# A change to a kernel

A Trainium2 kernel in Tile. Each change is traced through the code before it is run; then its result is given, and at the end why.

## The inputs

From the reference program:

~~~python
D_MODEL = 1024
BATCH = 1
SEQ = 512
DEPTH = 1
CTX_LEN = 256
GRID_W = 64
N_HEADS = 8
HEAD_DIM = 64
V_DIM = 2 * HEAD_DIM
QK_WIDTH = N_HEADS * 2 * HEAD_DIM
ATTN_WIDTH = N_HEADS * V_DIM
POOL_WINDOWS = (2, 4, 8, 16)
POOL_GROUPS = len(POOL_WINDOWS)
POOL_GROUP_DIM = 128
POOL_WIDTH = POOL_GROUPS * POOL_GROUP_DIM
N_BRANCH = 2
D_FF = 2816
ROPE_BASE = 10000.0
ROPE_AXIS_DIM = HEAD_DIM // 2
Q_BLOCK = 128
N_MOD = 9
EPS = 1e-6
Q_OFF = 0
K_OFF = Q_OFF + QK_WIDTH
V_OFF = K_OFF + QK_WIDTH
P_OFF = V_OFF + ATTN_WIDTH
G_OFF = P_OFF + POOL_WIDTH
IN_COLS = G_OFF + N_BRANCH * D_MODEL
kernel_name = "hybrid_diffattn_pool_macaron_dit"
_drawn_inputs = setup_inputs
def setup_inputs(seed: int = 0) -> dict:
    key = jax.random.key(seed)
    ks = jax.random.split(key, 21)
    def nrm(k, shape, s):
        return jax.random.normal(k, shape, jnp.float32) * s
    return {
        "x": nrm(ks[0], (BATCH, SEQ, D_MODEL), 1.0),
        "c": nrm(ks[1], (BATCH, D_MODEL), 1.0),
        "ctx": nrm(ks[2], (BATCH, CTX_LEN, D_MODEL), 1.0),
        "c_ctx": nrm(ks[3], (D_MODEL,), 1.0),
        "w_mod": nrm(ks[4], (DEPTH, D_MODEL, N_MOD * D_MODEL), 0.5 * D_MODEL ** -0.5),
        "b_mod": nrm(ks[5], (DEPTH, N_MOD * D_MODEL), 0.01),
        "g_norm": 1.0 + nrm(ks[6], (DEPTH, 3, D_MODEL), 0.02),
        "w_ffn_gu": nrm(ks[7], (DEPTH, 2, D_MODEL, 2 * D_FF), D_MODEL ** -0.5),
        "w_ffn_down": nrm(ks[8], (DEPTH, 2, D_FF, D_MODEL), D_FF ** -0.5),
        "w_in": nrm(ks[9], (DEPTH, D_MODEL, IN_COLS), D_MODEL ** -0.5),
        "lambda_q1": nrm(ks[10], (DEPTH, HEAD_DIM), 0.1),
        "lambda_k1": nrm(ks[11], (DEPTH, HEAD_DIM), 0.1),
        "lambda_q2": nrm(ks[12], (DEPTH, HEAD_DIM), 0.1),
        "lambda_k2": nrm(ks[13], (DEPTH, HEAD_DIM), 0.1),
        "g_subln": 1.0 + nrm(ks[14], (DEPTH, V_DIM), 0.02),
        "w_pool": nrm(ks[15], (DEPTH, POOL_GROUPS, POOL_GROUP_DIM, POOL_GROUP_DIM), POOL_GROUP_DIM ** -0.5),
        "pool_scale": 1.0 + nrm(ks[16], (DEPTH, POOL_WIDTH), 0.02),
        "w_branch_attn": nrm(ks[17], (DEPTH, ATTN_WIDTH, D_MODEL), ATTN_WIDTH ** -0.5),
        "w_branch_pool": nrm(ks[18], (DEPTH, POOL_WIDTH, D_MODEL), POOL_WIDTH ** -0.5),
        "w_out": nrm(ks[19], (DEPTH, D_MODEL, D_MODEL), D_MODEL ** -0.5),
        "g_final": 1.0 + nrm(ks[20], (D_MODEL,), 0.02),
    }
def setup_inputs(seed=0):
    import zlib
    import numpy as np
    out = dict(_drawn_inputs(seed))
    spreads = {}
    factors = {'b_mod': 5.408,
     'g_norm': 8.0,
     'lambda_q1': 200.0,
     'lambda_k1': 2.924,
     'lambda_q2': 50.704,
     'lambda_k2': 26.168,
     'g_subln': 200.0,
     'pool_scale': 69.341,
     'g_final': 27.467}
    for name, (base, spread) in spreads.items():
        noise = np.random.default_rng([zlib.crc32(name.encode()), seed]).standard_normal(out[name].shape)
        drawn = base * np.exp(spread * noise) if base else spread * noise
        out[name] = jnp.asarray(drawn.astype(out[name].dtype))
    for name, factor in factors.items():
        out[name] = (out[name] * factor).astype(out[name].dtype)
    return out
~~~

## The kernel

This version passes the check below.

~~~python
from collections import deque
from contextlib import ExitStack
import numpy as np
import concourse.bass as bass
import concourse.tile as tile
from concourse import mybir
from concourse._compat import with_exitstack
F32 = mybir.dt.float32
F32R = mybir.dt.float32r
AF = mybir.ActivationFunctionType
ALU = mybir.AluOpType
AX = mybir.AxisListType
PSUM = bass.MemoryType.PSUM
P = 128
D = 1024
KT = D // P
SEQ = 512
CTX = 256
KEYS = SEQ + CTX
FF = 2816
NJ = FF // P
HEADS = 8
WINDOWS = (2, 4, 8, 16)
GRID_W = 64
EPS = 1e-6
OUT_SCALE = 0.8
CHUNKS = (4, 4, 4, 4, 2, 4)
PARTS = 4
FILL_0, FILL_A, FILL_B = 3.9, 2.6, 2.6
Q_COL, K_COL, V_COL, U_COL, G_COL = 0, 1024, 2048, 3072, 3584
V_W = U_COL - V_COL
def shape_constants():
    t = np.arange(SEQ)
    row, col = t // GRID_W, t % GRID_W
    half = 16
    freqs = np.float32(10000.0) ** (-np.arange(half, dtype=np.float32) / np.float32(half))
    cs = np.zeros((2, P, SEQ), np.float32)
    for d in range(P):
        pos = row if (d % 64) < 32 else col
        ang = pos.astype(np.float32) * freqs[d % 16]
        cs[0, d] = np.cos(ang)
        cs[1, d] = np.sin(ang) * np.float32(-1.0 if d % 32 < 16 else 1.0)
    edge = np.zeros((len(WINDOWS), 16), np.float32)
    for g, w in enumerate(WINDOWS):
        lo = np.clip(t - w // 2, 0, SEQ)
        hi = np.clip(t + w - w // 2, 0, SEQ)
        r = np.float32(w) / (hi - lo).astype(np.float32)
        edge[g] = np.concatenate([r[:8], r[-8:]])
    edge = np.ascontiguousarray(np.broadcast_to(edge, (P,) + edge.shape))
    return {"rope": np.ascontiguousarray(cs.transpose(1, 0, 2)), "edge": edge,
            "ident": np.eye(P, dtype=np.float32)}
class Filler:
    def __init__(self):
        self.queue = deque()
        self.debt = 0.0
    def add(self, gen):
        self.queue.append(gen)
    def run(self, us):
        us += self.debt
        while us > 0 and self.queue:
            try:
                us -= next(self.queue[0])
            except StopIteration:
                self.queue.popleft()
        self.debt = us if self.queue else 0.0
    def finish(self, gen):
        while gen in self.queue:
            for _ in self.queue[0]:
                pass
            self.queue.popleft()
        self.debt = 0.0
@with_exitstack
def tile_layer(ctx: ExitStack, tc: tile.TileContext, a: dict, out: bass.AP):
    nc = tc.nc
    pool = lambda name, stack=ctx, **kw: stack.enter_context(
        tc.tile_pool(name=name, reuse_waits="tile", **kw))
    cst = pool("cst", bufs=1)
    wts = pool("wts", bufs=4)
    tmp = pool("tmp", bufs=8)
    hp = pool("hp", bufs=1)
    xo = pool("xo", bufs=1)
    dr = ctx.enter_context(tc.tile_pool(name="dr", bufs=1, space=bass.MemoryType.DRAM))
    LAT, CX = 0, 1
    def f32(ap):
        return ap.bitcast(F32)
    def scratch(n=512):
        t = tmp.tile([P, 512], F32, name="tmp")
        return t[:, 0:n]
    def split(hi, lo, src, lo_engine=None):
        nc.scalar.activation(out=hi, in_=src, func=AF.Copy)
        (lo_engine or nc.vector).tensor_tensor(out=lo, in0=src, in1=f32(hi), op=ALU.subtract)
    def weights(src, lo_engine=None):
        _, k, n = src.shape
        raw = wts.tile([P, 1024], F32, name="w_raw", bufs=3)
        hi = wts.tile([P, 1024], F32R, name="w_hi")
        lo = wts.tile([P, 1024], F32R, name="w_lo")
        v = lambda t: t[:, 0:k * n].rearrange("p (k n) -> p k n", n=n)
        nc.sync.dma_start(out=v(raw), in_=src)
        split(hi[:, 0:k * n], lo[:, 0:k * n], raw[:, 0:k * n], lo_engine)
        return v(hi), v(lo)
    def mm3(outs, wh, wl, acts, start, stop):
        for o, (ah, al) in zip(outs, acts):
            nc.tensor.matmul(out=o, lhsT=wh, rhs=ah, start=start, stop=False)
            nc.tensor.matmul(out=o, lhsT=wh, rhs=al, start=False, stop=False)
        for o, (ah, al) in zip(outs, acts):
            nc.tensor.matmul(out=o, lhsT=wl, rhs=ah, start=False, stop=stop)
        return sum(o.shape[-1] for o in outs) * 3 / 2400.0
    ident = cst.tile([P, P], F32, name="ident")
    c_col, bm_col, gn_col, gf_col, pscale_col, sub_col, NV = 0, 16, 88, 112, 120, 124, 125
    vecs = cst.tile([P, NV], F32, name="vecs")
    nc.sync.dma_start(out=vecs, in_=a["vecs"])
    vec = lambda c: vecs[:, c:c + 1]
    ones = cst.tile([P, P], F32, name="ones")
    nc.vector.memset(ones, 1.0)
    mean_w = cst.tile([P, P], F32, name="mean_w")
    nc.vector.memset(mean_w, 1.0 / D)
    eps = cst.tile([P, 1], F32, name="eps")
    nc.vector.memset(eps, EPS)
    eps_o = cst.tile([P, 1], F32, name="eps_o")
    nc.vector.memset(eps_o, EPS * 2.0 ** -16)
    cond = cst.tile([P, KT, 32], F32, name="cond")
    nc.vector.memset(cond, 0.0)
    dummy = cst.tile([P, 1], F32, name="dummy")
    psum_stack = ExitStack()
    psum = {"ring": pool("ps_a", psum_stack, bufs=7, space=PSUM)}
    ps_m = pool("ps_m", psum_stack, bufs=1, space=PSUM)
    def bank(n=512):
        t = psum["ring"].tile([P, 512], F32, name="ps")
        return t[:, 0:n]
    def table(func, after):
        nc.scalar.activation(out=dummy, in_=after[:, 0:1], func=func, scale=0.0, bias=eps)
    table(AF.Silu, eps)
    for s in range(2):
        nc.scalar.activation(out=cond[:, :, s], in_=vecs[:, c_col + 8 * s:c_col + 8 * s + 8], func=AF.Silu)
    gsub = cst.tile([P, 1], F32, name="gsub")
    nc.vector.tensor_scalar(out=gsub, in0=vec(sub_col), scalar1=OUT_SCALE * 2.0 ** -8, scalar2=None, op0=ALU.mult)
    edge = cst.tile([P, 4, 16], F32, name="edge")
    nlam = cst.tile([P, 1], F32, name="nlam")
    def lambdas():
        lrow = scratch(256).rearrange("p (a b) -> p a b", b=64)
        nc.sync.dma_start(out=lrow, in_=a["lams"].broadcast_to([P, 4, 64]))
        lp = scratch(128).rearrange("p (a b) -> p a b", b=64)
        nc.vector.tensor_tensor(out=lp, in0=lrow[:, 0::2, :], in1=lrow[:, 1::2, :], op=ALU.mult)
        ls = cst.tile([P, 2], F32, name="ls")
        nc.vector.tensor_reduce(out=ls, in_=lp, axis=AX.X, op=ALU.add)
        nc.scalar.activation(out=ls, in_=ls, func=AF.Exp)
        nc.vector.tensor_tensor(out=nlam, in0=ls[:, 1:2], in1=ls[:, 0:1], op=ALU.subtract)
        nc.vector.tensor_scalar(out=nlam, in0=nlam, scalar1=-0.2, scalar2=None, op0=ALU.add)
    mods = cst.tile([P, 72, 2], F32, name="mods")
    class StartMods:
        def __init__(self, part):
            self.part, self.tiles = part, {}
        def load(self, kt):
            wm = sw.tile([P, 2, 4, W0], F32, name="wm")
            nc.sync.dma_start(out=wm, in_=a["wm0"][self.part][:, kt:kt + 2].rearrange("p k h (l w) -> p k (h l) w", w=W0))
            for q in range(2):
                self.tiles[kt + q] = wm[:, q]
        def step(self, kt):
            if kt == 0:
                self.acc = ps_m.tile([P, 512], F32, name="acc")
            for j in range(4):
                nc.tensor.matmul(out=self.acc[32 * j:32 * j + 32, 0:W0], lhsT=cond[:, kt, :],
                                 rhs=self.tiles[kt][:, j, :], start=(kt == 0), stop=(kt == KT - 1))
        def finish(self):
            row = scratch(W0)
            nc.vector.tensor_copy(out=row, in_=self.acc[:, 0:W0])
            tp = bank(P)
            nc.tensor.transpose(out=tp, in_=row, identity=ident)
            b0 = 2 * self.part
            nc.vector.tensor_tensor(
                out=mods[:, 0:2 * KT].rearrange("p (h b) s -> p h b s", h=2)[:, :, b0:b0 + 2, :],
                in0=tp.rearrange("p (h l c) -> p h l c", h=2, l=2)[:, :, :, 0:2],
                in1=vecs[:, bm_col:bm_col + 2 * KT].rearrange("p (h b) -> p h b", h=2)[:, :, b0:b0 + 2]
                .unsqueeze(3).broadcast_to([P, 2, 2, 2]), op=ALU.add)
    class Mod:
        def __init__(self, i, pool_, streams, after=None):
            self.i, self.pool, self.streams, self.after = i, pool_, streams, after
        def step(self, kt):
            if kt % 2 == 0:
                self.wm = self.pool.tile([P, 2, D], F32, name="wm")
                if self.after is not None:
                    nc.gpsimd.tensor_copy(out=self.wm[:, 0, 0:1], in_=self.after)
                nc.gpsimd.dma_start(out=self.wm, in_=a["wm"][self.i - 2, kt // 2])
            if kt == 0:
                self.acc = [self.pool.tile([P, D], F32, name="macc", bufs=3) for _ in self.streams]
            for s, acc in zip(self.streams, self.acc):
                wm, c = self.wm[:, kt % 2], cond[:, kt, s:s + 1]
                if kt:
                    nc.vector.scalar_tensor_tensor(out=acc, in0=wm, scalar=c, in1=acc, op0=ALU.mult, op1=ALU.add)
                else:
                    nc.vector.tensor_scalar(out=acc, in0=wm, scalar1=c, scalar2=None, op0=ALU.mult)
        def finish(self):
            n, w = len(self.streams), D // 4
            ps = ps_m.tile([P, 512], F32, name="acc")[:, 0:n * w]
            for s in range(n):
                for j in range(4):
                    nc.tensor.matmul(out=ps[32 * j:32 * j + 32, s * w:(s + 1) * w], lhsT=ones[:, 0:32],
                                     rhs=self.acc[s][:, j * w:(j + 1) * w], start=True, stop=True)
            row = scratch(n * w)
            nc.scalar.activation(out=row, in_=ps, func=AF.Copy)
            tp = bank(n * 8)
            for c in range(2 * n):
                nc.tensor.matmul(out=tp[:, 4 * c:4 * c + 4], lhsT=row[:, c * P:(c + 1) * P], rhs=ident[:, 0::32],
                                 start=True, stop=True)
            b = slice(8 * self.i, 8 * self.i + 8)
            for s in range(n):
                nc.vector.tensor_tensor(
                    out=mods[:, b, s].rearrange("p (l c) -> p l c", c=2),
                    in0=tp[:, 8 * s:8 * s + 8].rearrange("p (c l) -> p l c", c=2),
                    in1=vecs[:, bm_col:][:, b].rearrange("p (l c) -> p l c", c=2), op=ALU.add)
    def mod(i, kt, s):
        return mods[:, 8 * i + kt, s:s + 1]
    def scale_vec(i, norm, kts=range(KT), ns=2):
        n = len(kts)
        t = mods[:, 8 * i + kts[0]:8 * i + kts[0] + n, 0:ns]
        g = vecs[:, gn_col + 8 * norm + kts[0]:gn_col + 8 * norm + kts[0] + n]
        nc.vector.scalar_tensor_tensor(out=t, in0=t, scalar=1.0, in1=g.unsqueeze(2).broadcast_to([P, n, ns]),
                                       op0=ALU.add, op1=ALU.mult)
    def gate_vec(i, ns=2):
        t = mods[:, 8 * i:8 * i + 8, 0:ns]
        nc.vector.tensor_scalar(out=t, in0=t, scalar1=0.5, scalar2=None, op0=ALU.mult)
    def square_acc(acc, x, first):
        if first:
            nc.scalar.activation(out=acc, in_=x, func=AF.Square)
        else:
            sq = scratch(x.shape[-1])
            nc.scalar.activation(out=sq, in_=x, func=AF.Square)
            nc.vector.tensor_tensor(out=acc, in0=acc, in1=sq, op=ALU.add)
    def spread(cols):
        n = cols.shape[-1]
        o = bank(n * P)
        for t in range(n):
            nc.tensor.transpose(out=o[:, t * P:(t + 1) * P], in_=cols[:, t:t + 1].broadcast_to([P, P]), identity=ident)
        return o
    def norm_rows(acc):
        n = acc.shape[-1]
        m = bank(n)
        nc.tensor.matmul(out=m, lhsT=mean_w, rhs=acc, start=True, stop=True)
        r = scratch(n)
        nc.scalar.activation(out=r, in_=m, func=AF.Sqrt, bias=eps)
        nc.vector.reciprocal(out=r, in_=r)
        return r
    def norm_apply(x, r, scale, shift, hi, lo, use_pool):
        t = scratch(x.shape[-1])
        nc.vector.scalar_tensor_tensor(out=t, in0=x, scalar=scale, in1=r, op0=ALU.mult, op1=ALU.mult)
        if use_pool:
            nc.scalar.activation(out=t, in_=t, func=AF.Identity, bias=shift)
            split(hi, lo, t, nc.gpsimd)
        else:
            nc.scalar.activation(out=hi, in_=t, func=AF.Identity, bias=shift)
            nc.vector.scalar_tensor_tensor(out=lo, in0=t, scalar=shift, in1=f32(hi), op0=ALU.add, op1=ALU.subtract)
    class Norm:
        def __init__(self, acc, xs, x0, s, scale_i, shift_i, h):
            self.acc, self.xs, self.x0, self.s, self.scale_i, self.shift_i, self.h = acc, xs, x0, s, scale_i, shift_i, h
        def stats(self):
            self.r = norm_rows(self.acc)
        def apply(self, kts, use_pool=True):
            x0, n, s = self.x0, self.acc.shape[-1], self.s
            for kt in kts:
                norm_apply(self.xs[kt][:, x0:x0 + n], self.r, mod(self.scale_i, kt, s), mod(self.shift_i, kt, s),
                           self.h[kt][:, 0, x0:x0 + n], self.h[kt][:, 1, x0:x0 + n], use_pool)
        def inserts(self, first):
            r = {first: self.stats}
            later = KT - 1 - first
            for q in range(later):
                kts = range(KT * q // later, KT * (q + 1) // later)
                r[first + 1 + q] = lambda kts=kts: self.apply(kts)
            return r
    hl = [hp.tile([P, 2, SEQ], F32R, name=f"hl{k}") for k in range(KT)]
    def stream_tile():
        t = xo.tile([P, KT, SEQ], F32, name="xo")
        return t, [t[:, k, :] for k in range(KT)]
    xl_all, xl = stream_tile()
    hctx_stack = ExitStack()
    hcp = pool("hcp", hctx_stack, bufs=1, side="right")
    HCW = CTX + 8
    hc_new = lambda: [hcp.tile([P, 2, HCW], F32R, name=f"hc{k}")[:, :, 0:CTX] for k in range(KT)]
    hc = hc_new()
    def h_act(h, kt, t0, t1):
        return h[kt][:, 0, t0:t1], h[kt][:, 1, t0:t1]
    class Hidden:
        def __init__(self, w_gu, j, apool, streams):
            self.w_gu, self.j, self.apool, self.streams = w_gu, j, apool, streams
            self.w = [None, None]
            self.ps = [None, None]
        def prepare(self, part):
            self.w[part] = weights(self.w_gu[part * NJ + self.j, 0])
        def products(self, part, kts, which=None):
            if self.w[part] is None:
                self.prepare(part)
            if self.ps[part] is None:
                self.ps[part] = [bank(n) for _, _, n in self.streams]
            wh, wl = self.w[part]
            idx = range(len(self.streams)) if which is None else which
            us = 0
            for kt in kts:
                us += mm3([self.ps[part][i] for i in idx], wh[:, kt, :], wl[:, kt, :],
                          [h_act(self.streams[i][0], kt, self.streams[i][1], self.streams[i][1] + self.streams[i][2])
                           for i in idx], kt == 0, kt == KT - 1)
            return us
        def close(self):
            total = sum(n for _, _, n in self.streams)
            self.hi = self.apool.tile([P, total], F32R, name="act_hi")
            self.lo = self.apool.tile([P, total], F32R, name="act_lo")
            off = 0
            for i, (_, _, n) in enumerate(self.streams):
                g = scratch(n)
                nc.scalar.activation(out=g, in_=self.ps[0][i], func=AF.Silu)
                nc.vector.tensor_tensor(out=g, in0=g, in1=self.ps[1][i], op=ALU.mult)
                split(self.hi[:, off:off + n], self.lo[:, off:off + n], g)
                off += n
            return self
        def all(self, between=None):
            self.products(0, range(KT))
            if between:
                between()
            self.products(1, range(KT))
            return self.close()
    no_after = lambda *_: None
    def ffn_down(w_down, j0, acts, spans, after=no_after, held=None, lo_engine=None):
        n = len(acts)
        held = {} if held is None else held
        for i in range(KT):
            i0 = i - i % 2
            if i0 not in held:
                held[i0] = weights(w_down[i0 // 2, 0, :, j0:j0 + n], lo_engine)
            wh, wl = held[i0]
            ws = slice((i - i0) * P, (i - i0 + 1) * P)
            outs = [bank(s[1]) for s in spans]
            for k in range(n):
                mm3(outs, wh[:, k, ws], wl[:, k, ws],
                    [(acts[k].hi[:, o:o + m], acts[k].lo[:, o:o + m]) for o, m, *_ in spans],
                    k == 0, k == n - 1)
            for po, (o, m, xs, x0, gate_i, s) in zip(outs, spans):
                xa = xs[i][:, x0:x0 + m]
                nc.vector.scalar_tensor_tensor(out=xa, in0=po, scalar=mod(gate_i, i, s), in1=xa,
                                               op0=ALU.mult, op1=ALU.add)
                after(i, s, x0, xa)
            yield i
    def run(gen, inserts=None):
        for i in gen:
            if inserts and i in inserts:
                inserts[i]()
    def ffn_chunks(w_gu, w_dn, apool, streams, spans, first, between, last):
        j, prev = 0, None
        for ci, nj in enumerate(CHUNKS):
            acts = []
            for jj in range(nj):
                acts.append(first.pop(0) if first else Hidden(w_gu, j + jj, apool, streams).all(between))
                if between:
                    between(ci, jj)
                if prev and (jj == nj - 1 if ci == len(CHUNKS) - 1 else jj == 0):
                    run(ffn_down(w_dn, *prev, spans))
            prev = (j, acts)
            j += nj
        last(*prev)
    class Stats:
        def __init__(self):
            self.acc = {}
        def __call__(self, i, s, x0, xa):
            if i == 0:
                self.acc[s, x0] = scratch(xa.shape[-1])
            square_acc(self.acc[s, x0], xa, i == 0)
    ffn_stack = ExitStack()
    xcp = pool("xcp", ffn_stack, bufs=1)
    xc_all = xcp.tile([P, KT, CTX], F32, name="xc")
    xc = [xc_all[:, k, :] for k in range(KT)]
    start_stack = ExitStack()
    sp = pool("sp", start_stack, bufs=4)
    W0 = D // (2 * PARTS)
    sw = pool("sw", start_stack, bufs=3 * PARTS)
    nc.sync.dma_start(out=xc_all, in_=a["cT"])
    for hf in range(2):
        ks = slice(4 * hf, 4 * hf + 4)
        nc.sync.dma_start(out=xl_all[:, ks], in_=a["xT"][:, ks])
    nc.scalar.dma_start(out=ident, in_=a["ident"])
    first_groups = [StartMods(p) for p in range(PARTS)]
    for kt in range(0, KT, 2):
        first_groups[0].load(kt)
    ssq = cst.tile([P, 6], F32, name="ssq")
    ss = bank(6)
    sqs = {}
    for s, xs, n in ((CX, xc, CTX), (LAT, xl, SEQ)):
        acc = sp.tile([P, n], F32, name=f"sq{s}", bufs=1)
        for kt in range(KT):
            if kt == 0:
                nc.scalar.activation(out=acc, in_=xs[kt], func=AF.Square)
            else:
                sq = sp.tile([P, SEQ], F32, name="sq")[:, 0:n]
                nc.scalar.activation(out=sq, in_=xs[kt], func=AF.Square)
                nc.vector.tensor_tensor(out=acc, in0=acc, in1=sq, op=ALU.add)
        for t in range(n // P):
            i = 2 * (1 - s) + t
            nc.tensor.matmul(out=ss[:, i:i + 1], lhsT=acc[:, t * P:(t + 1) * P], rhs=mean_w[:, 0:1], start=True, stop=True)
    nc.scalar.activation(out=ssq, in_=ss, func=AF.Sqrt, bias=eps)
    nc.vector.reciprocal(out=ssq, in_=ssq)
    rs = {}
    for s, i0, n in ((CX, 0, 2), (LAT, 2, 4)):
        rs[s] = scratch(n * P)
        nc.scalar.activation(out=rs[s], in_=spread(ssq[:, i0:i0 + n]), func=AF.Copy)
    w_gu1, w_dn1 = a["gu"][0], a["dn"][0]
    both = [(hl, 0, SEQ), (hc, 0, CTX)]
    KP = KT // PARTS
    first = [Hidden(w_gu1, j, None, both) for j in range(2)]
    early = [(first[0], 0), (first[0], 1), (first[1], 0)]
    for kt in range(KT):
        first_groups[0].step(kt)
    first_groups[0].finish()
    for p in range(PARTS):
        kts = range(p * KP, (p + 1) * KP)
        if p < len(early):
            early[p][0].prepare(early[p][1])
        if p + 1 < PARTS:
            for kt in range(0, KT, 2):
                first_groups[p + 1].load(kt)
        scale_vec(1, 0, kts)
        for kt in kts:
            for s, xs, h in ((CX, xc, hc), (LAT, xl, hl)):
                norm_apply(xs[kt], rs[s], mod(1, kt, s), mod(0, kt, s), h[kt][:, 0, :], h[kt][:, 1, :], False)
        pieces = [(u, kt) for n, u in enumerate(early) if n <= p for kt in (range((p + 1) * KP) if n == p else kts)]
        pieces.sort(key=lambda q: q[1])
        if p + 1 < PARTS:
            g = first_groups[p + 1]
            for kt in range(KT):
                for (h_, part), k in pieces[len(pieces) * kt // KT:len(pieces) * (kt + 1) // KT]:
                    h_.products(part, [k])
                g.step(kt)
            g.finish()
        else:
            for (h_, part), k in pieces:
                h_.products(part, [k])
    start_stack.close()
    modp = pool("modp", ffn_stack, bufs=2)
    actp = pool("actp", ffn_stack, bufs=7)
    for h_ in first:
        h_.apool = actp
    first[0].close()
    first[1].products(1, range(KT))
    first[1].close()
    pending = []
    for i in range(2, 9):
        m = Mod(i, modp, (LAT, CX) if i < 5 else (LAT,), hl[KT - 1][:, 0, 0:1].bitcast(F32) if i == 2 else None)
        pending += [(m.step, kt) for kt in range(KT)] + [(m.finish,)]
    def between(ci=None, jj=None):
        for _ in range(2 if ci is None or ci or jj == 1 else 1):
            if pending:
                f, *arg = pending.pop(0)
                f(*arg)
        if (ci, jj) == (1, 0):
            gate_vec(2)
        if (ci, jj) == (len(CHUNKS) - 1, 0):
            assert not pending
            scale_vec(4, 1)
            scale_vec(7, 2, ns=1)
            gate_vec(8, 1)
            nc.sync.dma_start(out=edge, in_=a["edge"])
            lambdas()
    def last1(j0, acts):
        nonlocal hl, hc
        hl = [hp.tile([P, 2, SEQ], F32R, name=f"hl{k}") for k in range(KT)]
        hc = hc_new()
        st, held = Stats(), {}
        run(ffn_down(w_dn1, j0, acts, [(SEQ, CTX, xc, 0, 2, CX)], st, held, nc.gpsimd), {1: lambda: table(AF.Sqrt, st.acc[CX, 0])})
        run(ffn_down(w_dn1, j0, acts, [(0, 256, xl, 0, 2, LAT)], st, held),
            Norm(st.acc[CX, 0], xc, 0, CX, 4, 3, hc).inserts(1))
        run(ffn_down(w_dn1, j0, acts, [(256, 256, xl, 256, 2, LAT)], st, held),
            Norm(st.acc[LAT, 0], xl, 0, LAT, 4, 3, hl).inserts(1))
        return Norm(st.acc[LAT, 256], xl, 256, LAT, 4, 3, hl)
    norm_last = []
    ffn_chunks(w_gu1, w_dn1, actp, both, [(0, SEQ, xl, 0, 2, LAT), (SEQ, CTX, xc, 0, 2, CX)],
               first, between, lambda *p: norm_last.append(last1(*p)))
    x_dram = dr.tile([KT, P, SEQ], F32, name="x_dram")
    psum_stack.close()
    ffn_stack.close()
    psum_att = ExitStack()
    psum["ring"] = pool("ps_b", psum_att, bufs=4, space=PSUM)
    ps_s = pool("ps_s", psum_att, bufs=2, space=PSUM)
    att = ExitStack()
    rp = pool("rp", att, bufs=1)
    vp = pool("vp", att, bufs=12)
    qp = pool("qp", att, bufs=2)
    ep = pool("ep", att, bufs=4)
    pp = pool("pp", att, bufs=1)
    sm = pool("sm", att, bufs=4)
    rope = rp.tile([P, 2, SEQ], F32, name="rope")
    nc.sync.dma_start(out=rope, in_=a["rope"])
    swap = [(i + 16) % 32 for i in range(32)]
    top, bot = slice(0, 64), slice(64, 128)
    def in_unit(col):
        return a["wi"][col // P - (V_W // P if col >= U_COL else 0), 0]
    def projection(col, streams, done, lo_engine=None):
        wh, wl = weights(in_unit(col), lo_engine)
        outs = []
        for h, t0, n in streams:
            o = bank(n)
            outs.append(o)
            for kt in range(KT):
                us = mm3([o], wh[:, kt, :], wl[:, kt, :], [h_act(h, kt, t0, t0 + n)], kt == 0, kt == KT - 1)
                if kt == KT - 1:
                    done(len(outs) - 1, o)
                yield us
    def rotate(src, eng):
        sh = scratch()
        nc.vector.stream_shuffle(sh, src, swap)
        eng.tensor_tensor(out=sh, in0=sh, in1=rope[:, 1, :], op=ALU.mult)
        t = scratch()
        nc.vector.tensor_tensor(out=t, in0=src, in1=rope[:, 0, :], op=ALU.mult)
        eng.tensor_tensor(out=t, in0=t, in1=sh, op=ALU.add)
        return t
    qk, v = {}, {}
    def keys(hd):
        k = qp.tile([P, 2, KEYS], F32R, name="k")
        qk.setdefault(hd, {})["k"] = k
        off = nc.gpsimd if hd else nc.vector
        def done(i, o):
            sl = slice(0, CTX) if i == 0 else slice(CTX, KEYS)
            t, eng = (o, nc.vector) if i == 0 else (rotate(o, off), off)
            split(k[top, 0, sl], k[bot, 0, sl], t[top], eng)
            split(k[bot, 1, sl], k[top, 1, sl], t[bot], eng)
        yield from projection(K_COL + hd * P, [(hc, 0, CTX), (hl, 0, SEQ)], done, off)
    def queries(hd):
        q = qp.tile([P, 2, SEQ], F32R, name="q")
        ql = qp.tile([P, SEQ], F32R, name="ql")
        qk.setdefault(hd, {}).update(q=q, ql=ql)
        off = nc.gpsimd if hd else nc.vector
        def done(i, o):
            t = rotate(o, off)
            nc.vector.tensor_scalar(out=t, in0=t, scalar1=0.125, scalar2=None, op0=ALU.mult)
            for c, own, other in ((0, top, bot), (1, bot, top)):
                split(q[own, c, :], ql[own, :], t[own], off)
                nc.scalar.activation(out=q[other, c, :], in_=t[own], func=AF.Copy)
        yield from projection(Q_COL + hd * P, [(hl, 0, SEQ)], done, off)
    def values(quarter):
        parts = [weights(a["wv"][quarter, i], nc.gpsimd if quarter else nc.vector) for i in range(2)]
        v[quarter] = []
        for t in range(6):
            h, t0 = (hc, t * P) if t < 2 else (hl, (t - 2) * P)
            o = bank(256)
            for kt in range(KT):
                hh, hlo = h_act(h, kt, t0, t0 + P)
                vh, vl = (w[:, kt % 4, :] for w in parts[kt // 4])
                nc.tensor.matmul(out=o, lhsT=hh, rhs=vh, start=(kt == 0), stop=False)
                nc.tensor.matmul(out=o, lhsT=hh, rhs=vl, start=False, stop=False)
                nc.tensor.matmul(out=o, lhsT=hlo, rhs=vh, start=False, stop=(kt == KT - 1))
                if kt == KT - 1:
                    vh = vp.tile([P, 256], F32R, name="v_hi")
                    vl = vp.tile([P, 256], F32R, name="v_lo")
                    split(vh, vl, o)
                    v[quarter].append((vh, vl))
                if kt % 2:
                    yield 0.65
    v0 = values(0)
    for _ in range(8):
        next(v0)
    norm_last[0].stats()
    for kt in range(KT):
        next(v0)
        norm_last[0].apply([kt])
    nc.sync.dma_start(out=x_dram.rearrange("k p t -> p k t"), in_=xl_all)
    table(AF.Exp, norm_last[0].r)
    _, o_raw = stream_tile()
    def part_of(gen, n):
        for _ in range(n):
            yield next(gen)
    fill = Filler()
    for g in (v0, keys(0), queries(0)):
        for _ in g:
            pass
    need = {}
    for hd in range(1, HEADS):
        for g in (keys(hd), queries(hd)):
            fill.add(g)
            need[hd] = g
        if hd % 2:
            vg = values((hd + 1) // 2) if hd + 1 < HEADS else None
        if vg:
            fill.add(part_of(vg, 12))
    u_ps = {}
    us = []
    PAD = 8
    def pool_windows(g, u):
        w = WINDOWS[g]
        cur, ln, step = u, SEQ + 2 * PAD, 1
        while step < w:
            nxt = hcp.tile([P, SEQ + 2 * PAD], F32, name=f"hc{4 + (g % 2) * 2 + (0 if step in (1, 4) else 1)}")
            nc.gpsimd.tensor_tensor(out=nxt[:, 0:ln - step], in0=cur[:, 0:ln - step], in1=cur[:, step:ln], op=ALU.add)
            cur, ln, step = nxt, ln - step, 2 * step
        b0 = PAD - w // 2
        for c0, e0 in ((0, 0), (SEQ - 8, 8)):
            cs_ = slice(b0 + c0, b0 + c0 + 8)
            nc.vector.tensor_tensor(out=cur[:, cs_], in0=cur[:, cs_], in1=edge[:, g, e0:e0 + 8], op=ALU.mult)
        u = u[:, PAD:PAD + SEQ]
        nc.vector.scalar_tensor_tensor(out=u, in0=cur[:, b0:b0 + SEQ], scalar=1.0 / w, in1=u,
                                       op0=ALU.mult, op1=ALU.subtract)
        return u
    def u_proj(g):
        def done(i, o):
            u = hcp.tile([P, SEQ + 2 * PAD], F32, name=f"hc{g}")
            nc.vector.memset(u[:, 0:PAD], 0.0)
            nc.vector.memset(u[:, PAD + SEQ:], 0.0)
            nc.scalar.activation(out=u[:, PAD:PAD + SEQ], in_=o, func=AF.Copy)
            us.append(pool_windows(g, u))
        yield from projection(U_COL + g * P, [(hl, 0, SEQ)], done, nc.gpsimd)
    def scores(hd, qi):
        q, ql, k = qk[hd]["q"], qk[hd]["ql"], qk[hd]["k"]
        qs = slice(qi * P, (qi + 1) * P)
        st = sm.tile([P, 8], F32, name="st")
        e = []
        for c, own in ((0, top), (1, bot)):
            s = ps_s.tile([P, 2, 512], F32, name="sc")
            for n in range(2):
                ks = slice(n * 384, (n + 1) * 384)
                nc.tensor.matmul(out=s[:, n, 0:384], lhsT=q[:, c, qs], rhs=k[:, c, ks], start=True, stop=False)
                nc.tensor.matmul(out=s[:, n, 0:384], lhsT=ql[own, qs], rhs=k[own, c, ks], start=False, stop=True)
            s = s[:, :, 0:384]
            mx = st[:, c:c + 1]
            nc.vector.tensor_reduce(out=mx, in_=s, axis=AX.XY, op=ALU.max, negate=True)
            ec = ep.tile([P, 2, 384], F32, name="e")
            nc.scalar.activation(out=ec, in_=s, func=AF.Exp, bias=mx, accum_out=st[:, 2 + c:3 + c])
            e.append(ec)
        nc.vector.reciprocal(out=st[:, 4:6], in_=st[:, 2:4])
        nc.vector.tensor_tensor(out=st[:, 6:7], in0=st[:, 5:6], in1=nlam, op=ALU.mult)
        nc.scalar.activation(out=e[1], in_=e[1], func=AF.Copy, scale=st[:, 6:7])
        nc.vector.scalar_tensor_tensor(out=e[0], in0=e[0], scalar=st[:, 4:5], in1=e[1], op0=ALU.mult, op1=ALU.add)
        return e[0].rearrange("p a b -> p (a b)")
    pt = {}
    def flip(hd, qi, prob):
        if qi % 2 == 0:
            for n, kk in (("a", 4), ("b", 2)):
                pt[n] = (pp.tile([P, kk, 256], F32R, name=f"p{n}_hi"), pp.tile([P, kk, 256], F32R, name=f"p{n}_lo"))
        c0 = (qi % 2) * P
        for n, k0, kk in (("a", 0, 4), ("b", 4, 2)):
            tp = bank(kk * P)
            for j in range(kk):
                nc.tensor.transpose(out=tp[:, j * P:(j + 1) * P], in_=prob[:, (k0 + j) * P:(k0 + j + 1) * P],
                                    identity=ident)
            hi, lo = (t[:, :, c0:c0 + P] for t in pt[n])
            split(hi, lo, tp.rearrange("p (k q) -> p k q", q=P))
    def attend(hd, half):
        ve = (hd % 2) * P
        o = bank(256)
        for t in range(6):
            vh, vl = v[hd // 2][t]
            ph, pl = pt["a"] if t < 4 else pt["b"]
            mm3([o], vh[:, ve:ve + P], vl[:, ve:ve + P], [(ph[:, t % 4, :], pl[:, t % 4, :])], t == 0, t == 5)
        nc.vector.tensor_scalar(out=o_raw[hd][:, half * 256:(half + 1) * 256], in0=o, scalar1=2.0 ** 66,
                                scalar2=-2.0 ** 66, op0=ALU.min, op1=ALU.max)
    osum = cst.tile([P, HEADS, 4], F32, name="osum")
    def head_squares(hd):
        sq = scratch()
        nc.scalar.activation(out=sq, in_=o_raw[hd], func=AF.Square, scale=2.0 ** -8)
        ss = bank(4)
        for t in range(4):
            nc.tensor.matmul(out=ss[:, t:t + 1], lhsT=sq[:, t * P:(t + 1) * P], rhs=ones[:, 0:1], start=True, stop=True)
        nc.vector.tensor_copy(out=osum[:, hd, :], in_=ss)
    def head_scale(h0, h1):
        ss = osum[:, h0:h1, :]
        r = cst.tile([P, HEADS, 4], F32, name="orms")[:, 0:h1 - h0, :]
        nc.scalar.activation(out=r, in_=ss, func=AF.Sqrt, scale=1.0 / P, bias=eps_o)
        nc.vector.reciprocal(out=r, in_=r)
        nc.vector.scalar_tensor_tensor(out=ss, in0=ss, scalar=2.0 ** 112, in1=r, op0=ALU.is_lt, op1=ALU.mult)
    def head_norm(hd):
        o = o_raw[hd]
        nc.vector.scalar_tensor_tensor(out=o, in0=o, scalar=gsub, in1=spread(osum[:, hd, :]), op0=ALU.mult, op1=ALU.mult)
    prev = None
    fill.run(FILL_0)
    for hd in range(HEADS):
        if hd:
            fill.finish(need[hd])
        if hd == HEADS - 1:
            for g in range(4):
                fill.add(u_proj(g))
        for qi in range(4):
            prob = scores(hd, qi)
            fill.run(FILL_A)
            if prev:
                flip(*prev)
                fill.run(FILL_B)
                if prev[1] % 2:
                    attend(prev[0], prev[1] // 2)
            if hd and qi == 1:
                head_squares(hd - 1)
            if hd == HEADS - 1 and qi == 3:
                head_scale(0, HEADS - 1)
            prev = (hd, qi, prob)
    while fill.queue:
        fill.run(100)
    flip(*prev)
    def mm_group(wsrc, acts):
        wh, wl = weights(wsrc)
        o = bank()
        k = len(acts)
        for kt in range(k):
            mm3([o], wh[:, kt, :], wl[:, kt, :], [acts[kt]], kt == 0, kt == k - 1)
        return o
    def gates(i, dst):
        hact = [h_act(hl, kt, 0, SEQ) for kt in range(KT)]
        for b in range(2):
            nc.scalar.activation(out=dst[b], in_=mm_group(in_unit(G_COL + b * D + i * P), hact), func=AF.Sigmoid)
        return dst
    sig = {0: gates(0, [scratch(), scratch()])}
    attend(HEADS - 1, 1)
    for hd in range(HEADS - 1):
        head_norm(hd)
    att.close()
    psum_att.close()
    psum["ring"] = pool("ps_c", bufs=8, space=PSUM)
    br = ExitStack()
    def pair(n, p=None):
        p = p or yp
        return p.tile([P, SEQ], F32R, name=f"{n}_hi"), p.tile([P, SEQ], F32R, name=f"{n}_lo")
    yp4 = pool("yp4", br, bufs=1)
    pin = []
    for g in range(4):
        t = pair(f"y{4 + g}", yp4)
        split(*t, us[g])
        pin.append(t)
    hctx_stack.close()
    op = pool("op", br, bufs=1)
    yp = pool("yp", br, bufs=1)
    sgp = pool("sgp", br, bufs=3)
    head_squares(HEADS - 1)
    head_scale(HEADS - 1, HEADS)
    oh = [(op.tile([P, SEQ], F32R, name=f"o_hi{k}"), op.tile([P, SEQ], F32R, name=f"o_lo{k}")) for k in range(HEADS)]
    new_sig = lambda: [sgp.tile([P, SEQ], F32, name=f"sg{b}") for b in range(2)]
    sig[1] = gates(1, new_sig())
    head_norm(HEADS - 1)
    for k in range(HEADS):
        split(*oh[k], o_raw[k])
    wph, wpl = weights(a["wpool"])
    po = []
    for g in range(4):
        o = bank()
        mm3([o], wph[:, g, :], wpl[:, g, :], [pin[g]], True, True)
        t = scratch()
        nc.vector.tensor_scalar(out=t, in0=o, scalar1=vec(pscale_col + g), scalar2=None, op0=ALU.mult)
        po.append(pair(f"po{g}"))
        split(*po[g], t)
    sig[2] = gates(2, new_sig())
    xl_all, xl = stream_tile()
    nc.sync.dma_start(out=xl_all, in_=x_dram.rearrange("k p t -> p k t"))
    ys = []
    for i in range(KT):
        sa, sp_ = sig.pop(i)
        p_ps = mm_group(a["wp"][i, 0], po)
        nc.vector.tensor_tensor(out=sp_, in0=sp_, in1=p_ps, op=ALU.mult)
        a_ps = mm_group(a["wa"][i, 0], oh)
        nc.vector.tensor_tensor(out=sa, in0=sa, in1=a_ps, op=ALU.mult)
        nc.vector.tensor_tensor(out=sa, in0=sa, in1=sp_, op=ALU.add)
        ys.append(pair(f"y{i}", yp4 if i >= 4 else yp))
        split(*ys[i], sa)
        if i + 3 < KT:
            sig[i + 3] = gates(i + 3, new_sig())
    hl = [hp.tile([P, 2, SEQ], F32R, name=f"hl{k}") for k in range(KT)]
    st = Stats()
    def merge_out(t0):
        for i in range(KT):
            wh, wl = weights(a["wo"][i, 0], nc.gpsimd if i % 2 else nc.vector)
            o = bank(256)
            for kt in range(KT):
                mm3([o], wh[:, kt, :], wl[:, kt, :], [tuple(y[:, t0:t0 + 256] for y in ys[kt])], kt == 0, kt == KT - 1)
            xa = xl[i][:, t0:t0 + 256]
            nc.vector.scalar_tensor_tensor(out=xa, in0=o, scalar=mod(5, i, LAT), in1=xa, op0=ALU.mult, op1=ALU.add)
            st(i, LAT, t0, xa)
            yield i
    run(merge_out(0), {4: lambda: table(AF.Sqrt, st.acc[LAT, 0])})
    run(merge_out(256), Norm(st.acc[LAT, 0], xl, 0, LAT, 7, 6, hl).inserts(0))
    br.close()
    ap2 = pool("ap2", bufs=8)
    fp = pool("fp", bufs=2)
    w_gu2, w_dn2 = a["gu"][1], a["dn"][1]
    lat = [(hl, 0, SEQ)]
    first = [Hidden(w_gu2, j, ap2, [(hl, 0, 256), (hl, 256, 256)]) for j in range(2)]
    norm_last = Norm(st.acc[LAT, 256], xl, 256, LAT, 7, 6, hl)
    first[0].products(0, range(KT), [0])
    norm_last.stats()
    first[0].products(1, range(KT), [0])
    norm_last.apply(range(KT))
    first[1].products(0, range(KT), [0])
    table(AF.Silu, norm_last.r)
    for h_, part in ((first[0], 0), (first[0], 1)):
        h_.products(part, range(KT), [1])
    first[0].close()
    first[1].products(0, range(KT), [1])
    first[1].products(1, range(KT))
    first[1].close()
    class Final:
        def __init__(self, t0, st):
            self.t0, self.st, self.xg, self.tp = t0, st, {}, {}
        def __call__(self, i, s, x0, xa):
            self.st(i, s, x0, xa)
            xg = fp.tile([P, 256], F32, name=f"xg{i}")
            nc.vector.tensor_scalar(out=xg, in0=xa, scalar1=vec(gf_col + i), scalar2=None, op0=ALU.mult)
            self.xg[i] = xg
        def flip(self, i):
            for tt in range(2):
                if i % 4 == 0:
                    self.tp[tt, i // 4] = bank()
                nc.tensor.transpose(out=self.tp[tt, i // 4][:, (i % 4) * P:(i % 4 + 1) * P],
                                    in_=self.xg[i][:, tt * P:(tt + 1) * P], identity=ident)
        def scale(self):
            acc = self.st.acc[LAT, self.t0]
            m = bank(2)
            for tt in range(2):
                nc.tensor.matmul(out=m[:, tt:tt + 1], lhsT=acc[:, tt * P:(tt + 1) * P], rhs=mean_w[:, 0:1],
                                 start=True, stop=True)
            r = fp.tile([P, 2], F32, name="fr")
            nc.scalar.activation(out=r, in_=m, func=AF.Sqrt, bias=eps)
            nc.vector.reciprocal(out=r, in_=r)
            for hf in range(2):
                for tt in range(2):
                    res = fp.tile([P, 512], F32, name=f"res{hf}{tt}")
                    if tt:
                        nc.scalar.activation(out=res, in_=self.tp[tt, hf], func=AF.Copy, scale=r[:, tt:tt + 1])
                    else:
                        nc.vector.tensor_scalar(out=res, in0=self.tp[tt, hf], scalar1=r[:, tt:tt + 1], scalar2=None,
                                                op0=ALU.mult)
                    tok = self.t0 + tt * P
                    (nc.scalar if tt else nc.sync).dma_start(out=out[tok:tok + P, hf * 512:(hf + 1) * 512], in_=res)
    def last2(j0, acts):
        st, held = Stats(), {}
        f = [Final(0, st), Final(256, st)]
        run(ffn_down(w_dn2, j0, acts, [(0, 256, xl, 0, 8, LAT)], f[0], held),
            {i: (lambda i=i: (f[0].flip(i - 1), i == 1 and table(AF.Sqrt, st.acc[LAT, 0]))) for i in range(1, KT)})
        steps = {i: (lambda i=i: f[1].flip(i - 1)) for i in range(3, KT)}
        steps[0] = lambda: (f[0].flip(KT - 1), f[0].scale())
        steps[2] = lambda: (f[1].flip(0), f[1].flip(1))
        run(ffn_down(w_dn2, j0, acts, [(256, 256, xl, 256, 8, LAT)], f[1], held), steps)
        f[1].flip(KT - 1)
        f[1].scale()
    ffn_chunks(w_gu2, w_dn2, ap2, lat, [(0, SEQ, xl, 0, 8, LAT)], first, None, last2)
def lay_out(v):
    def units(w, k, n):
        r, c = w.shape
        return w.reshape(r // (k * P), k, P, c // n, n).transpose(3, 0, 2, 1, 4)
    def rows(t):
        return t.reshape(-1, P)
    w_mod, w_in = v["w_mod"][0], v["w_in"][0]
    w0 = D // PARTS
    vecs = [v["c"][0], v["c_ctx"], v["b_mod"][0], v["g_norm"][0], v["g_final"], v["pool_scale"][0], v["g_subln"][0]]
    r = {
        "xT": v["x"][0].T.reshape(KT, P, SEQ).transpose(1, 0, 2),
        "cT": v["ctx"][0].T.reshape(KT, P, CTX).transpose(1, 0, 2),
        "vecs": np.concatenate([rows(t) for t in vecs]).T,
        "lams": np.stack([v[n][0] for n in ("lambda_q1", "lambda_k1", "lambda_q2", "lambda_k2")])[None],
        "wm0": w_mod[:, 0:2 * D].reshape(KT, P, 2, PARTS, w0).transpose(3, 1, 0, 2, 4),
        "wm": units(w_mod[:, 2 * D:], 2, D),
        "gu": np.stack([units(w, KT, P) for w in v["w_ffn_gu"][0]]),
        "dn": np.stack([units(w, NJ, 2 * P) for w in v["w_ffn_down"][0]]),
        "wi": units(np.concatenate([w_in[:, :V_COL], w_in[:, U_COL:]], axis=1), KT, P),
        "wv": units(w_in[:, V_COL:U_COL], 4, 2 * P),
        "wa": units(v["w_branch_attn"][0], KT, P),
        "wp": units(v["w_branch_pool"][0], 4, P),
        "wo": units(v["w_out"][0], KT, P),
        "wpool": v["w_pool"][0].transpose(1, 0, 2),
    }
    r.update(shape_constants())
    return {n: np.ascontiguousarray(t) for n, t in r.items()}
def kernel(**inputs):
    import concourse.bacc as bacc
    from concourse.bass_utils import run_bass_kernel_spmd
    nc = bacc.Bacc("TRN2", target_bir_lowering=False, num_devices=1)
    arrays = lay_out({n: np.asarray(t) for n, t in inputs.items()})
    aps = {n: nc.dram_tensor(f"in_{n}", v.shape, mybir.dt.from_np(v.dtype), kind="ExternalInput").ap()
           for n, v in arrays.items()}
    out = nc.dram_tensor("out", (1, SEQ, D), F32, kind="ExternalOutput").ap()
    with tile.TileContext(nc, schedule_with_timeline_sim=True) as tc:
        tile_layer(tc, aps, out[0])
    r = run_bass_kernel_spmd(nc, [{f"in_{n}": v for n, v in arrays.items()}], core_ids=[0])
    return r.results[0]["out"]
~~~

## The check

Each version is built for the chip and then run in the instruction-level simulator with its race detector on. The run must end, and the outputs must be finite and agree with the reference within bounds. A version can fail by a data race, a semaphore race, a deadlock, NaN or inf, wrong values, a read of memory that it has not written, or a refusal by the build. The simulator fills memory that was never written with NaN and refuses most reads of bytes that still belong to an earlier tile. Tile gives a tile its slot at its first write; tiles of one tag take their slots in the order in which the code first writes them, while other ready work may be reordered; a deadlock over slots is found when the kernel is built. The race detector takes semaphore waits and drains, with what follows from them, as order. Queue order serves between TensorE's matmuls and transposes, except in the row-tile case below; on another engine it does not order a compute instruction's write after an earlier compute instruction's read, whatever the distance. It also counts as data races, when nothing orders them, two engines on one PSUM bank and 32-partition quadrant, reads included; two matmuls from different row tiles of one tiling mode into one bank and quadrant; and two Pool instructions in which different Q7 cores both read or both write the same 16 partitions, the cores being counted from each operand's start partition. A wait on an engine's compute instruction covers its earlier compute instructions. Most reads of SBUF or PSUM bytes last written under another tensor's name are refused, padding included.

## Change 1, to the kernel above

~~~diff
--- before.py
+++ after.py
@@ -147,6 +147,9 @@
         nc.vector.tensor_tensor(out=nlam, in0=ls[:, 1:2], in1=ls[:, 0:1], op=ALU.subtract)
         nc.vector.tensor_scalar(out=nlam, in0=nlam, scalar1=-0.2, scalar2=None, op0=ALU.add)
     mods = cst.tile([P, 72, 2], F32, name="mods")
+    half = cst.tile([P, 48], F32, name="half")
+    nc.vector.memset(half, 0.0)
+    nc.vector.memset(half[:, 16:32], 1.0)
     class StartMods:
         def __init__(self, part):
             self.part, self.tiles = part, {}
@@ -189,25 +192,27 @@
                     nc.vector.scalar_tensor_tensor(out=acc, in0=wm, scalar=c, in1=acc, op0=ALU.mult, op1=ALU.add)
                 else:
                     nc.vector.tensor_scalar(out=acc, in0=wm, scalar1=c, scalar2=None, op0=ALU.mult)
+        def total(self):
+            n, w = len(self.streams), D // 4
+            ps = ps_m.tile([P, 512], F32, name="acc")[:, 0:w]
+            for j in range(4):
+                for s in range(n):
+                    nc.tensor.matmul(out=ps[32 * j:32 * j + 32, :], lhsT=half[:, 16 - 16 * s:48 - 16 * s],
+                                     rhs=self.acc[s][:, j * w:(j + 1) * w], start=(s == 0), stop=(s == n - 1))
+            self.row = scratch(w)
+            nc.scalar.activation(out=self.row, in_=ps, func=AF.Copy)
         def finish(self):
-            n, w = len(self.streams), D // 4
-            ps = ps_m.tile([P, 512], F32, name="acc")[:, 0:n * w]
-            for s in range(n):
-                for j in range(4):
-                    nc.tensor.matmul(out=ps[32 * j:32 * j + 32, s * w:(s + 1) * w], lhsT=ones[:, 0:32],
-                                     rhs=self.acc[s][:, j * w:(j + 1) * w], start=True, stop=True)
-            row = scratch(n * w)
-            nc.scalar.activation(out=row, in_=ps, func=AF.Copy)
-            tp = bank(n * 8)
-            for c in range(2 * n):
-                nc.tensor.matmul(out=tp[:, 4 * c:4 * c + 4], lhsT=row[:, c * P:(c + 1) * P], rhs=ident[:, 0::32],
-                                 start=True, stop=True)
-            b = slice(8 * self.i, 8 * self.i + 8)
-            for s in range(n):
-                nc.vector.tensor_tensor(
-                    out=mods[:, b, s].rearrange("p (l c) -> p l c", c=2),
-                    in0=tp[:, 8 * s:8 * s + 8].rearrange("p (c l) -> p l c", c=2),
-                    in1=vecs[:, bm_col:][:, b].rearrange("p (l c) -> p l c", c=2), op=ALU.add)
+            n = len(self.streams)
+            tp = bank(8 * n)
+            for c in range(2):
+                nc.tensor.matmul(out=tp[:, 4 * n * c:4 * n * (c + 1)], lhsT=self.row[:, c * P:(c + 1) * P],
+                                 rhs=ident[:, 0::32 // n], start=True, stop=True)
+            b = 8 * self.i
+            nc.vector.tensor_tensor(
+                out=mods[:, b:b + 8, 0:n].rearrange("p (l c) s -> p l c s", c=2),
+                in0=tp.rearrange("p (c l s) -> p l c s", c=2, s=n),
+                in1=vecs[:, bm_col + b:bm_col + b + 8].rearrange("p (l c) -> p l c", c=2).unsqueeze(3)
+                .broadcast_to([P, 4, 2, n]), op=ALU.add)
     def mod(i, kt, s):
         return mods[:, 8 * i + kt, s:s + 1]
     def scale_vec(i, norm, kts=range(KT), ns=2):
@@ -350,7 +355,7 @@
                 if between:
                     between(ci, jj)
                 if prev and (jj == nj - 1 if ci == len(CHUNKS) - 1 else jj == 0):
-                    run(ffn_down(w_dn, *prev, spans))
+                    run(ffn_down(w_dn, *prev, spans), between and {2: between, 5: between})
             prev = (j, acts)
             j += nj
         last(*prev)
@@ -440,9 +445,10 @@
     pending = []
     for i in range(2, 9):
         m = Mod(i, modp, (LAT, CX) if i < 5 else (LAT,), hl[KT - 1][:, 0, 0:1].bitcast(F32) if i == 2 else None)
-        pending += [(m.step, kt) for kt in range(KT)] + [(m.finish,)]
+        pending += [(m.step, kt) for kt in range(KT)] + [(m.total,), (m.finish,)]
+    early_done = lambda: len(pending) <= 60
     def between(ci=None, jj=None):
-        for _ in range(2 if ci is None or ci or jj == 1 else 1):
+        for _ in range(2 if early_done() or jj == 1 else 1):
             if pending:
                 f, *arg = pending.pop(0)
                 f(*arg)
~~~

### Trace

1. The diff, hunk by hunk.
 - A new `cst` tile `half` [128, 48] F32, with two vector memsets.
 - `Mod.finish` is divided. `total` does PE sums into the `ps_m` tag `acc` (one bank, 256 columns) and an ACT copy into a `tmp` slot kept as `self.row`. `finish` takes a `ps` ring bank `tp`, does two matmuls against `ident[:, 0::32 // n]`, and one vector add into `mods`.
 - `ffn_chunks` passes inserts `{2: between, 5: between}` to `run` when `between` is set.
 - `pending` gets ten entries per Mod instead of nine. `between` pops two if `early_done()` or `jj == 1`, else one.

2. `half`. Columns 0-15 are 0, 16-31 are 1, 32-47 are 0. For s = 0 the slice 16:48 is 16 ones, then 16 zeros. For s = 1 the slice 0:32 is 16 zeros, then 16 ones. So in quadrant j, rows 32j..32j+15 hold the LAT sum and rows 32j+16..32j+31 hold the CX sum. The second memset overwrites part of the first on the same engine, and Tile orders the overlap. The last stop, 48, is the tile's width. In bounds.

3. Does the accumulation survive the start flags? The loop is j outside, s inside. For each j, `start=(s == 0)` opens and `stop=(s == n - 1)` closes before the next j. The Trainium skill's PSUM page states that `first_mm` clears bits over the bank times the quadrants the matmul writes. Output 32j:32j+32 is one quadrant, so j = 1 does not touch quadrant 0, and the s = 1 matmul adds. Zero weights times a finite `acc` add zero. All four use K = 128, so they differ by column tile and not by row tile. With n = 1 each is a single start and stop. Sound.

4. Are the indices of the new `finish` right? With n = 2, `ident[:, 0::16]` picks rows 0, 16, ..., 112, i.e. position 2j + s. `tp` column is 8c + 2j + s, which `"p (c l s) -> p l c s"` reads with l = j. The target index in `mods` is b + 2l + c. The data at `row[:, c*128 + m]` in quadrant j is element 256j + 128c + m, i.e. block 2j + c. These agree. With n = 1 the stride is 32, the width 4, and the column 4c + j; they agree again. The operands are [128, 4, 2, n] on all three sides, with one PSUM input to VectorE. Legal.

5. Could holding `self.row` from `total` to `finish` exhaust the eight `tmp` slots? Successive `between` calls have at most one `close` between them, with two scratches for the two streams. `ffn_down` here uses `no_after`, so takes none. At most about two further slots are taken before `finish` frees the row. No cycle arises. `acc` is released by the ACT copy in `total`, before the next `total` writes.

6. The pop count, by hand. `pending` starts with 7 × 10 = 70 entries. Mod 2's are steps 0-7 (entries 1-8), `total` (9), `finish` (10). `early_done` is `len(pending) <= 60`, first true after ten pops, and is evaluated once per `between` call.
 - `(0,0)`: `first.pop(0)`, so no middle call; 70 > 60 and jj = 0, one pop; total 1.
 - `(0,1)`: again from `first`; `jj == 1`, two pops; total 3.
 - jj = 2: `Hidden.all(between)` calls `between()` with jj None, one pop, 4; then `(0,2)`, one pop, 5.
 - jj = 3: middle call 6, then `(0,3)` 7.
 - ci = 1, jj = 0: middle call 8; then `between(1, 0)`: 62 remain, 62 > 60, jj = 0, one pop; total 9.

7. What follows in that same call? After the loop, `if (ci, jj) == (1, 0): gate_vec(2)`. Nine entries have been run: eight steps and `total`. Entry 10, Mod 2's `finish`, is still in `pending`. In the previous code the sequence was 1, 2, 2, 1, 2, 1 = 9 pops by `(0,3)`, and nine entries included `finish`, so `gate_vec(2)` came after it.

8. Does any other line write the bytes? `gate_vec(2)` reads `mods[:, 16:24, 0:2]`. `StartMods.finish` writes `mods[:, 0:2 * KT]`, i.e. 0:16. `scale_vec(1, 0, kts)` rewrites 8:16. `mods` has no memset and is a `cst` tile with one slot. Mod 2's `finish` is the sole writer of 16:24, and is traced later. Dependencies follow trace order, so Tile makes the later write wait for this read rather than the reverse. No reordering saves it.

9. Could the insert rescue it? Inserts run inside `run(ffn_down(...))`, which starts after `between(ci, jj)` returns. Then i = 0, 1, 2 use `mod(2, i, s)` from the unwritten gate, and only after i = 2 does the insert pop `finish`. That write also discards the 0.5 factor, since `gate_vec(2)` has already run. The read in `gate_vec(2)` is still met first.

10. Does the builder stop first at `assert not pending`? 61 remain after `(1,0)`. The insert at 2 pops one (60), the insert at 5 pops two (58). jj = 1, 2, 3 pop four each (46). Chunk 2 pops 4 + 4 + 12, leaving 26; chunk 3 the same, leaving 6. Chunk 4's jj = 0 leaves 2 and its inserts leave 0. The assertion holds, and the other gates 4, 7 and 8 are complete by then. SBUF growth is 192 bytes of data per partition, too small to sum up.

11. Weighing. The new matmuls, indices and slots hold up. The schedule is one pop short: `gate_vec(2)` reads 16 columns of `mods` that nothing has written, on every schedule. That memory holds the simulator's NaN fill, so NaN spreading into `xl` would be the consequence, but the cause met first is the read of never-written memory. The forecast is a failure by that read, with a NaN report as the nearest alternative.

Verdict before the run: it reads memory that it has not written, or goes out of bounds (chance of passing: 3 in 100).

### Result

The version read memory that it had not written, or went out of bounds.

~~~text
RuntimeError: Attempt to read data for sbuf tensor mods_99 (id: 17) accessed memory that's uninitialized
~~~

## Trying a fix

Steps 6 to 8 of the trace found this fault: `mods_99` in the message is the tile `mods`, whose columns 16:24 `gate_vec(2)` reads after nine pops. The tenth must precede it; the call `between(1, 0)` sees 62 entries, so the threshold 60 becomes 62.

~~~diff
--- before.py
+++ after.py
@@ -447,5 +447,5 @@
         m = Mod(i, modp, (LAT, CX) if i < 5 else (LAT,), hl[KT - 1][:, 0, 0:1].bitcast(F32) if i == 2 else None)
         pending += [(m.step, kt) for kt in range(KT)] + [(m.total,), (m.finish,)]
-    early_done = lambda: len(pending) <= 60
+    early_done = lambda: len(pending) <= 62
     def between(ci=None, jj=None):
         for _ in range(2 if early_done() or jj == 1 else 1):
~~~

The call `between(1, 0)` now pops `total` and `finish`, leaving 60, so all of columns 16:24 is written before `gate_vec(2)`. From there pops come in pairs: 44 remain after chunk 1, 24 after chunk 2, 4 after chunk 3 and none after `between(4, 0)`, so the assertion holds. The `self.row` slot is held only within one call. A second fault hidden by the first read, in the new sums or their layout, is the remaining risk. Chance of passing: 93 in 100.

The patched version passed the check.

The run confirms that ten entries run before `gate_vec(2)` and that the new sums and layout hold in the simulator; the patched version was not run on a chip. The patch cures the fault. It gives up one part of the slower start: from `between(1, 0)` on, each call pops two. The same order could come from the pop count in `between` itself.

## Why change 1 failed

The deciding rule is in the code: a producer popped by count must come before its consumer in program order, since Tile cannot make a read wait for a write traced later. Before the change, the faster rate and the shorter queue put `finish` nine entries in, all popped by `(0, 3)`.

A chip would be harmed too: `ffn_down` would scale its sums by stale gate bytes for `i` = 0, 1, 2, and every later use of that gate would lack the factor 0.5 (not run).

The trace in hindsight. The forecast was right, by the real cause. Steps 6 and 7 decided it; the recount agrees, as do step 10's remainders of 61, 58, 46, 26, 6 and 0.

Step 8 is false in "sole writer of 16:24": `gate_vec(2)` also writes those columns, in place, though only after reading them. Step 10 misnames 4 and 7 as gates: the code passes them to `scale_vec`, and only 8 goes to `gate_vec`; its count is not affected.

The result settles the read. The patched version passes, which in the simulator also settles the doubts over `half`, the start flags, the `mods` indices and the `tmp` slots in steps 2 to 5. The order flaw of step 9, a gate left unhalved, is absent from the patched version.

To carry over. When a change adds entries to a work queue drained by count, or alters the drain rate, recount the pops up to each fixed-position consumer such as `gate_vec(2)`, counting the pops in the consumer's own call.
